# A change to a kernel

A Trainium2 kernel in raw Bass. Each change is traced through the code before it is run; then its result is given, and at the end why.

## The inputs

From the reference program:

~~~python
D_MODEL = 1024
BATCH = 1
SEQ = 256
DEPTH = 2
CHUNK = 64
Q_BLOCK = 128
HEAD_DIM = 64
EPS = 1e-6
ROPE_THETA = 500000.0
ROPE_DIMS = HEAD_DIM // 4
A_HEADS = 4
A_VDIM = 2 * HEAD_DIM
B_HEADS = 8
B_LEFT_CHUNKS = 8
B_BAND = (B_LEFT_CHUNKS + 1) * CHUNK
REL_CLIP = 128
C_HEADS = 8
BRANCH_WIDTH = 512
N_BRANCH = 3
PEER_HEADS = 8
N_KEYS = 128
N_EXPERTS = N_KEYS * N_KEYS
PEER_QDIM = 256
PEER_HALF = PEER_QDIM // 2
PEER_TOPK = 16
PEER_TOKEN_BLOCK = 128
A_QK_W = A_HEADS * 2 * HEAD_DIM
A_V_W = A_HEADS * A_VDIM
B_W = B_HEADS * HEAD_DIM
C_W = C_HEADS * HEAD_DIM
GATE_W = N_BRANCH * D_MODEL
SPLIT_SIZES = (A_QK_W, A_QK_W, A_V_W, B_W, B_W, B_W, C_W, C_W, C_W, GATE_W)
SPLIT_POINTS = tuple(int(v) for v in np.cumsum(SPLIT_SIZES)[:-1])
IN_COLS = sum(SPLIT_SIZES)
kernel_name = 'hybrid_diff_band_stickbreak_peer'
_drawn_inputs = setup_inputs
def setup_inputs(seed: int = 0) -> dict:
    key = jax.random.key(seed)
    ks = jax.random.split(key, 20)
    nrm = lambda k, shape, sc: jax.random.normal(k, shape, jnp.float32) * sc
    gain = lambda k, shape: 1.0 + 0.02 * jax.random.normal(k, shape, jnp.float32)
    return {
        'x': nrm(ks[0], (BATCH, SEQ, D_MODEL), 1.0),
        'norm1_g': gain(ks[1], (DEPTH, D_MODEL)),
        'w_in': nrm(ks[2], (DEPTH, D_MODEL, IN_COLS), D_MODEL ** -0.5),
        'a_qnorm_g': gain(ks[3], (DEPTH, HEAD_DIM)),
        'a_knorm_g': gain(ks[4], (DEPTH, HEAD_DIM)),
        'lam_q1': nrm(ks[5], (DEPTH, HEAD_DIM), 0.1),
        'lam_k1': nrm(ks[6], (DEPTH, HEAD_DIM), 0.1),
        'lam_q2': nrm(ks[7], (DEPTH, HEAD_DIM), 0.1),
        'lam_k2': nrm(ks[8], (DEPTH, HEAD_DIM), 0.1),
        'a_subln_g': gain(ks[9], (DEPTH, A_VDIM)),
        'b_qnorm_g': gain(ks[10], (DEPTH, HEAD_DIM)),
        'b_knorm_g': gain(ks[11], (DEPTH, HEAD_DIM)),
        'b_rel_bias': nrm(ks[12], (DEPTH, B_HEADS, 2 * REL_CLIP + 1), 0.1),
        'w_branch': nrm(ks[13], (DEPTH, N_BRANCH, BRANCH_WIDTH, D_MODEL), BRANCH_WIDTH ** -0.5),
        'w_out': nrm(ks[14], (DEPTH, D_MODEL, D_MODEL), D_MODEL ** -0.5),
        'norm2_g': gain(ks[15], (DEPTH, D_MODEL)),
        'peer_wq': nrm(ks[16], (DEPTH, D_MODEL, PEER_HEADS * PEER_QDIM), D_MODEL ** -0.5),
        'peer_subkeys': nrm(ks[17], (DEPTH, 2, PEER_HEADS, N_KEYS, PEER_HALF), PEER_HALF ** -0.5),
        'peer_u': nrm(ks[18], (DEPTH, N_EXPERTS, D_MODEL), D_MODEL ** -0.5),
        'peer_v': nrm(ks[19], (DEPTH, N_EXPERTS, D_MODEL), PEER_HEADS ** -0.5),
    }
def setup_inputs(seed=0):
    import zlib
    import numpy as np
    out = dict(_drawn_inputs(seed))
    spreads = {}
    factors = {'b_qnorm_g': 4.161, 'b_knorm_g': 4.197}
    for name, (base, spread) in spreads.items():
        noise = np.random.default_rng([zlib.crc32(name.encode()), seed]).standard_normal(out[name].shape)
        drawn = base * np.exp(spread * noise) if base else spread * noise
        out[name] = __import__('jax').numpy.asarray(drawn.astype(out[name].dtype))
    for name, factor in factors.items():
        out[name] = (out[name] * factor).astype(out[name].dtype)
    return out
~~~

## The kernel

This version passes the check below. Parts that the changes do not touch are left out, as marked.

~~~python
import math
from contextlib import ExitStack
import numpy as np
import concourse.bass as bass
from concourse import mybir
D, T, LAYERS = 1024, 256, 2
P = 128
TT = T // P
KC = D // P
HD = 64
A_HEADS, B_HEADS, C_HEADS = 4, 8, 8
PEER_HEADS, KEYS, TOPK = 8, 128, 16
REL = 128
SLOTS, SLOT = 4, 1024
N_QKV, N_GATE, N_BR, N_OUT, N_WQ = 36, 24, 12, 8, 16
N_STREAM = N_QKV + N_GATE + N_BR + N_OUT + N_WQ
PAIRS = KEYS // 2
N_LAYER = N_STREAM + 4 * PAIRS
ROUNDS = N_LAYER // SLOTS
N_USED = 27 + 12 + 6 + 8
UP_ORDER = (2, 1, 0)
EPS = 1e-6
SCALE = HD ** -0.5
NEG = -1e30
C_N1, C_N2, C_SUB, C_LAMI, C_OML, C_COS, C_SIN = 0, 8, 16, 17, 18, 19, 35
C_GAIN, C_LAM = 51, 307
N_PAR = 563
TOK, VV, QKT, GATE, YT, MRG, BIAS, SCR = 0, 6144, 9216, 15360, 21504, 24576, 26624, 28672
ROPE, LAMW, PAR, MASKS = MRG, MRG + 256, SCR + 3072, SCR + 3072 + 608
SRING, PTR, YSQ, YAN, UPT = 0, 1536, 2560, 3584, 4608
PQT, SSB, CAND, EQ, TOPV, TOPI, TOPF, BV, BP, PAB, PABF, BEST_D = (
# ... lines 32 to 34 left out
    def __init__(self, sem, per_layer, start=0):
        self.sem, self.per_layer, self.start = sem, per_layer, start
    def at(self, layer, n):
        return layer * self.per_layer + (self.start + n)
class Count:
    def __init__(self):
        self.n = 0
    def one(self, ins):
        self.n += 1
def build(nc, x_in, stream, w_u, w_v, subk, params, bias_in, out):
    F = mybir.dt.float32
    FR = mybir.dt.float32r
    U32 = mybir.dt.uint32
    ALU = mybir.AluOpType
    ACT = mybir.ActivationFunctionType
    AX = mybir.AxisListType
    ctx = ExitStack()
    with ctx:
        def sb(name, shape, dt=F):
            return ctx.enter_context(nc.sbuf_tensor(name, shape, dt))
        def sem(name):
            return ctx.enter_context(nc.semaphore(name))
        def overlay(*tensors):
            with ExitStack() as region:
                return [region.enter_context(nc.sbuf_tensor(n, shape, dt)) for n, shape, dt in tensors]
# ... lines 60 to 72 left out
        raw = sb("raw", [P, SLOTS, SLOT])
        w_hi = sb("w_hi", [P, SLOTS, SLOT], FR)
        w_lo = sb("w_lo", [P, SLOTS, SLOT], FR)
        hT_hi = sb("hT_hi", [P, KC, T], FR)
        hT_lo = sb("hT_lo", [P, KC, T], FR)
        hot_i, hot_j = overlay(("hot_i", [P, 2, 4, P], F), ("hot_j", [P, 2, 4, P], F))
        wgt_hi, wgt_lo = overlay(("wgt_hi", [P, 2, 512], FR), ("wgt_lo", [P, 2, 512], FR))
        x = sb("x", [P, TT, D])
        route, = overlay(("route", [P, 3, T], F))
        act_h = sb("act_h", [P, 2, 512])
        _, m_hi, m_lo = overlay(("at_tok", [P, TOK + 8], F), ("m_hi", [P, KC, T], FR), ("m_lo", [P, KC, T], FR))
        _, y_hi, y_lo = overlay(("at_qkt", [P, QKT], F), ("y_hi", [P, 3, 4, T], FR), ("y_lo", [P, 3, 4, T], FR))
        arena = sb("arena", [P, KEYS * T])
        ps = ctx.enter_context(nc.psum_tensor("ps", [P, 8, 512], F))
# ... lines 87 to 127 left out
        G = view(0, KEYS, T)
# ... lines 129 to 134 left out
        x_loaded = sem("x_loaded")
        w_loaded = [Signal(sem(f"w_loaded{s}"), ROUNDS * 16) for s in range(SLOTS)]
        hi_ready = Signal(sem("hi_ready"), N_LAYER, SLOTS)
        w_ready = Signal(sem("w_ready"), N_LAYER, SLOTS)
        w_used = Signal(sem("w_used"), N_USED)
        masks_ready = Signal(sem("masks_ready"), 1)
        y_split = Signal(sem("y_split"), 3)
# ... lines 142 to 198 left out
        hot_ready = Signal(sem("hot_ready"), 64)
        g_mm = Signal(sem("g_mm"), 64, 2)
        g_ready = Signal(sem("g_ready"), 64, 4)
        h_mm = Signal(sem("h_mm"), PAIRS, 2)
        gelu_ready = Signal(sem("gelu_ready"), PAIRS, 2)
        wgt_ready = Signal(sem("wgt_ready"), PAIRS, 2)
        v_mm = Signal(sem("v_mm"), PAIRS, 2)
        dve_chain, act_chain, pool_chain = sem("dve_chain"), sem("act_chain"), sem("pool_chain")
        dve_loop = sem("dve_loop")
        seen_sp, seen_dve, seen_pool, seen_pe = sem("seen_sp"), sem("seen_dve"), sem("seen_pool"), sem("seen_pe")
        stored = sem("stored")
        M_CT, M_G0, M_CZ, M_G4, M_G8, M_ABT = 18, 22, 26, 32, 36, 40
        def proj_bank(m):
            return m % 8 if m < 18 else (m - 18) % 4
        def gate_m(g):
            return (M_G0, M_G4, M_G8)[g // 4] + g % 4
        def used(n):
            if n < N_QKV:
                cb, k = n // 4, n % 4
                return (proj_mm, 2 * cb + 2) if k == 3 else (w_used, 3 * cb + k + 1)
            n -= N_QKV
            if n < N_GATE:
                return (proj_mm, gate_m(n // 2) + 1) if n % 2 else (w_used, 27 + n // 2 + 1)
            n -= N_GATE
            if n < N_BR:
                return up_mm, n + 1
            n -= N_BR
            if n < N_OUT:
                return (wout_mm, 2 * (n // 4) + 2) if n % 4 == 3 else (w_used, 39 + 3 * (n // 4) + n % 4 + 1)
            n -= N_OUT
            return (pq_mm, n // 2 + 1) if n % 2 else (w_used, 45 + n // 2 + 1)
        SCORE_BANK = (2, 6)
        def by_head(i):
            return (i % 8) // 4, i % 4
# ... lines 233 to 238 left out
        @block.sync
        def _(sp):
            sp.dma_start(x[:], x_in).then_inc(x_loaded, 16)
            def load(layer, n, slot, source):
                sp.wait_ge(w_ready.sem, w_ready.at(layer, n + 1 - SLOTS))
                sp.sem_inc(seen_sp, 1)
                sp.dma_start(raw[:, slot, :], source).then_inc(w_loaded[slot].sem, 16)
            with sp.Fori(0, LAYERS) as layer:
                with sp.Fori(0, N_STREAM // SLOTS) as r:
                    for k in range(SLOTS):
                        load(layer, r * SLOTS + k, k,
                             stream[bass.ds(layer * N_STREAM + (r * SLOTS + k), 1), :, :].rearrange(
                                 "a p n -> p (a n)"))
                def load_u(j, n, slot):
                    load(layer, n, slot, w_u[bass.ds(layer * KEYS + j, 1), :, :].rearrange("a p n -> p (a n)"))
                def load_v(j, n, slot):
                    load(layer, n, slot, w_v[bass.ds(layer, 1), :, bass.ds(j, 1), :].rearrange(
                        "a p b n -> p (a b n)"))
                for e in range(2):
                    load_u(e, N_STREAM + e, e)
                with sp.Fori(0, PAIRS - 1) as p:
                    for e in range(2):
                        load_u(p * 2 + (2 + e), p * 4 + (N_STREAM + 2 + e), 2 + e)
                    for e in range(2):
                        load_v(p * 2 + e, p * 4 + (N_STREAM + 4 + e), e)
                for e in range(2):
                    load_v(KEYS - 2 + e, N_LAYER - 2 + e, 2 + e)
            sp.wait_ge(layer_done.sem, layer_done.at(LAYERS, 0))
            sp.dma_start(out, x[:]).then_inc(stored, 16)
            sp.wait_ge(stored, 16)
        @block.gpsimd
        def _(pool):
            own = Count()
            def fill(t, value):
                own.one(nc.gpsimd.memset(t, value).then_inc(pool_chain, 1))
            fill(ident[:], 0.0)
            fill(blockmask[:], 0.0)
            fill(half_neg[:], -0.5)
            pool.wait_ge(pool_chain, own.n)
            own.one(nc.gpsimd.affine_select(out=ident[:], in_=ident[:], compare_op=ALU.not_equal, fill=1.0,
                                              base=0, pattern=[[-1, P]], channel_multiplier=1).then_inc(pool_chain, 1))
            own.one(nc.gpsimd.memset(blockmask[0:64, P + 64:2 * P], NEG).then_inc(pool_chain, 1))
            own.one(nc.gpsimd.iota(iota[:], pattern=[[1, P]], base=0, channel_multiplier=0,
                                     allow_small_or_imprecise_dtypes=True).then_inc(pool_chain, 1))
            pool.wait_ge(pool_chain, own.n)
            pool.sem_inc(constants, 1)
            pool.wait_ge(pool_chain, own.n)
            pool.sem_clear(pool_chain)
            own.n = 0
            with pool.Fori(0, LAYERS) as layer:
                pool.wait_ge(layer_done.sem, layer_done.at(layer, 0))
                pool.sem_inc(seen_pool, 1)
                for mask in (ones, strict, below):
                    own.one(nc.gpsimd.memset(mask, 1.0).then_inc(pool_chain, 1))
                pool.wait_ge(pool_chain, own.n)
                own.one(nc.gpsimd.affine_select(out=strict, in_=strict, compare_op=ALU.is_gt, fill=0.0, base=0,
                                                pattern=[[1, P]], channel_multiplier=-1).then_inc(pool_chain, 1))
                nc.gpsimd.affine_select(out=below, in_=below, compare_op=ALU.is_gt, fill=0.0, base=0,
                                        pattern=[[-1, P]], channel_multiplier=1).then_inc(masks_ready.sem, 1)
                def inverse_root(dst, src, count, wait_for, n, ready):
                    pool.wait_ge(wait_for.sem, wait_for.at(layer, n))
                    pool.sem_inc(seen_pool, 1)
                    own.one(nc.gpsimd.tensor_scalar(dst, src, 1.0 / count, EPS, ALU.mult, ALU.add).then_inc(pool_chain, 1))
                    pool.wait_ge(pool_chain, own.n)
                    nc.gpsimd.tensor_tensor(dst, dst, half_neg[:, 0:dst.shape[-1]], ALU.pow
                                            ).then_inc(ready.sem, 1)
                for t in range(TT):
                    inverse_root(rstd[:, t:t + 1], ssq[:, t:t + 1], D, squared, t + 1, rstd_ready)
                pool.wait_ge(bias_loaded.sem, bias_loaded.at(layer, 16))
                pool.sem_inc(seen_pool, 1)
                nc.gpsimd.tensor_tensor(bias[:], bias[:],
                                        blockmask[:].unsqueeze(1).broadcast_to([P, B_HEADS, 2 * P]),
                                        ALU.add).then_inc(bias_ready.sem, 1)
                for i in range(8):
                    inverse_root(qk_rs[:, i, :], qk_ss[:, i, :], HD, ss_ready, i + 1, qkrs_ready)
                for t in range(TT):
                    inverse_root(ya_rs[:, t, :], ya_ss[:, t, :], P, ya_ssr, t + 1, ya_rsr)
                for t in range(TT):
                    inverse_root(rstd[:, t:t + 1], ssq[:, t:t + 1], D, squared, TT + t + 1, rstd_ready)
                pool.wait_ge(pool_chain, own.n)
                pool.sem_clear(pool_chain)
                own.n = 0
        @block.tensor
        def _(pe):
            mm = nc.tensor.matmul
            for s in (h_mm, v_mm, g_mm):
                pe.sem_inc(s.sem, s.start)
            def product(out_, left, right, start, stop, group=False):
                mm(out_, left[0], right[0], start=start, stop=False, skip_group_check=group)
                mm(out_, left[0], right[1], start=False, stop=False, skip_group_check=group)
                return mm(out_, left[1], right[0], start=False, stop=stop, skip_group_check=group)
            pe.wait_ge(constants, 1)
            def transposes(dst, src, count):
                for q in range(count):
                    last = nc.tensor.transpose(dst[:, q * P:(q + 1) * P], src[:, q * P:(q + 1) * P], ident[:])
                return last
            with pe.Fori(0, LAYERS) as layer:
# ... lines 336 to 369 left out
                    def bank_free(t):
                        if 2 * cb + t >= 8:
                            pe.wait_ge(proj_ev.sem, proj_ev.at(layer, 2 * cb + t - 7))
                    by_token((hT_hi, hT_lo), lambda t: proj_bank(2 * cb + t), 4 * cb, proj_mm, bank_free)
                def feature_tile(m, ten, t):
                    transposes(ps[:, proj_bank(m), :], tok[:, ten, t, :], 4).then_inc(proj_mm.sem, 1)
# ... lines 376 to 378 left out
                def gate_tiles(g0):
                    for g in range(g0, g0 + 4):
                        pe.wait_ge(proj_ev.sem, proj_ev.at(layer, gate_m(g) - 3))
                        by_feature(proj_bank(gate_m(g)), N_QKV + 2 * g, proj_mm)
# ... lines 383 to 511 left out
                    last = mm(ps[:, 4 + n, :], ident[:], x[:, n // 2, (n % 2) * 512:(n % 2 + 1) * 512],
                              start=True, stop=False, skip_group_check=True)
                last.then_inc(x_parked.sem, 1)
                for t in range(TT):
                    pe.wait_ge(rt_ready.sem, rt_ready.at(layer, t + 1))
                    transposes(ps[:, t, :], rt_tok[:, t, :, :].rearrange("p a b -> p (a b)"), 3
                               ).then_inc(rtT_mm.sem, 1)
                pe.wait_ge(route_ready.sem, route_ready.at(layer, 2))
                pe.sem_inc(seen_pe, 1)
                with pe.Fori(0, T // 16) as it:
                    for b in range(4):
                        pe.wait_ge(hot_ready.sem, hot_ready.at(layer, it * 4 + (b + 1)))
                        pe.wait_ge(g_ready.sem, g_ready.at(layer, it * 4 + (b - 3)))
                        for q in range(4):
                            last = mm(ps[:, b, q * P:(q + 1) * P], hot_i[:, b % 2, q, :],
                                      hot_j[:, b % 2, q, :], start=True, stop=True)
                        last.then_inc(g_mm.sem, 1)
                def hidden(p, k, slot, n):
                    pe.wait_ge(gelu_ready.sem, gelu_ready.at(layer, p - 1))
                    for e in range(2):
                        pe.wait_ge(w_ready.sem, w_ready.at(layer, n + (e + 1)))
                        for kc in range(KC):
                            last = product(ps[:, k, e * T:(e + 1) * T],
                                           [w[:, slot + e, kc * P:(kc + 1) * P] for w in (w_hi, w_lo)],
                                           [h[:, kc, :] for h in (hT_hi, hT_lo)], start=(kc == 0), stop=(kc == KC - 1))
                    last.then_inc(h_mm.sem, 1)
                def expert_out(p, k, slot, n, final=False):
                    pe.wait_ge(wgt_ready.sem, wgt_ready.at(layer, p + 1))
                    for e in range(2):
                        pe.wait_ge(w_ready.sem, w_ready.at(layer, n + (e + 1)))
                        for t in range(TT):
                            for half in range(2):
                                last = product(ps[:, 4 + 2 * t + half, :],
                                               [w[:, k, e * T + t * P:e * T + (t + 1) * P] for w in (wgt_hi, wgt_lo)],
                                               [w[:, slot + e, half * 512:(half + 1) * 512] for w in (w_hi, w_lo)],
                                               start=False, stop=(final and e == 1), group=True)
                    last.then_inc(v_mm.sem, 1)
                def u_and_v(p, k):
                    hidden(p + 1, 1 - k, 2, p * 4 + (N_STREAM + 2))
                    expert_out(p, k, 0, p * 4 + (N_STREAM + 4))
                pe.wait_ge(g_ready.sem, g_ready.at(layer, 64))
                hidden(0, 0, 0, N_STREAM)
                u_and_v(0, 0)
                with pe.Fori(0, PAIRS // 2 - 1) as it:
                    u_and_v(it * 2 + 1, 1)
                    u_and_v(it * 2 + 2, 0)
                expert_out(PAIRS - 1, 1, 2, N_LAYER - 2, final=True)
        @block.scalar
        def _(act):
            f = nc.scalar.activation
            own = Count()
            for s in (g_ready, gelu_ready, hi_ready):
                act.sem_inc(s.sem, s.start)
            act.wait_ge(x_loaded, 16)
            act.wait_ge(constants, 1)
            with act.Fori(0, LAYERS) as layer:
# ... lines 568 to 570 left out
                act.dma_start(bias[:].rearrange("p a b -> p (a b)"),
                              bias_in[bass.ds(layer, 1), :, :].rearrange("a p n -> p (a n)")).then_inc(bias_loaded.sem, 16)
                def split(n):
                    if n < SLOTS:
                        act.wait_ge(v_mm.sem, v_mm.at(layer, n // 2 - 1))
                    else:
                        sig, count = used(n - SLOTS)
                        act.wait_ge(sig.sem, sig.at(layer, count))
                    w = w_loaded[n % SLOTS]
                    act.wait_ge(w.sem, w.at(layer, 16 * (n // SLOTS + 1)))
                    f(w_hi[:, n % SLOTS, :], raw[:, n % SLOTS, :], ACT.Copy).then_inc(hi_ready.sem, 1)
                def square_sums():
                    for t in range(TT):
                        f(nsq[:, t, :], x[:, t, :], ACT.Square, accum_out=ssq[:, t:t + 1]
                          ).then_inc(squared.sem, 1)
# ... lines 586 to 603 left out
                def take_feature_tile(m, ten, t):
                    act.wait_ge(proj_mm.sem, proj_mm.at(layer, m + 1))
                    f(qkT[:, ten, :, t * P:(t + 1) * P], ps[:, proj_bank(m), :].rearrange("p (a b) -> p a b", a=4),
                      ACT.Copy).then_inc(proj_ev.sem, 1)
# ... lines 608 to 677 left out
                    split(n + SLOTS)
                act.wait_ge(x_mid.sem, x_mid.at(layer, 4))
                square_sums()
                for n in range(N_WQ // 2):
                    if n < 6:
                        for k in range(2):
                            split(N_STREAM - N_WQ + 2 * n + k + SLOTS)
                    act.wait_ge(pq_mm.sem, pq_mm.at(layer, n + 1))
                    f(pqT[:, 2 * n:2 * n + 2, :], ps[:, 4 + n % 4, :].rearrange("p (a b) -> p a b", a=2),
                      ACT.Copy).then_inc(pq_ready.sem, 1)
                for n in range(8):
                    act.wait_ge(s_mm.sem, s_mm.at(layer, n + 1))
                    f(scores[:, n // 4, (n % 4) * 4:(n % 4) * 4 + 4, :],
                      ps[:, n, :].rearrange("p (a b) -> p a b", a=4), ACT.Copy).then_inc(s_ready.sem, 1)
                for t in range(TT):
                    act.wait_ge(best_ready.sem, best_ready.at(layer, t + 1))
                    f(bd[:, t, :], bd[:, t, :], ACT.Exp).then_inc(best_exp.sem, 1)
                    act.wait_ge(rtT_mm.sem, rtT_mm.at(layer, t + 1))
                    f(route[:, :, t * P:(t + 1) * P], ps[:, t, 0:3 * P].rearrange("p (a b) -> p a b", a=3),
                      ACT.Copy).then_inc(route_ready.sem, 1)
                with act.Fori(0, T // 16) as it:
                    for b in range(4):
                        act.wait_ge(g_mm.sem, g_mm.at(layer, it * 4 + (b + 1)))
                        f(G[:, :, bass.ds(it * 16 + b * 4, 4)],
                          ps[:, b, :].rearrange("p (t j) -> p j t", t=4), ACT.Copy
                          ).then_inc(g_ready.sem, 1)
                def split_e(slot, rnd, sig, count):
                    act.wait_ge(sig.sem, sig.at(layer, count))
                    act.wait_ge(w_loaded[slot].sem, w_loaded[slot].at(layer, rnd * 16 + 16))
                    f(w_hi[:, slot, :], raw[:, slot, :], ACT.Copy).then_inc(hi_ready.sem, 1)
                def experts(p, k, first=False):
                    rnd = p + N_STREAM // SLOTS
                    for e in range(2):
                        sig, count = used(N_STREAM - 2 + e) if first else (h_mm, p + 1)
                        split_e(2 + e, rnd, sig, count)
                    act.wait_ge(h_mm.sem, h_mm.at(layer, p + 1))
                    act.wait_ge(wgt_ready.sem, wgt_ready.at(layer, p - 1))
                    f(act_h[:, k, :], ps[:, k, :], ACT.Gelu).then_inc(gelu_ready.sem, 1)
                    for e in range(2):
                        sig, count = (h_mm, 1) if first else (v_mm, p)
                        split_e(e, rnd + 1, sig, count)
                for e in range(2):
                    split_e(e, N_STREAM // SLOTS, *used(N_STREAM - SLOTS + e))
                experts(0, 0, first=True)
                with act.Fori(0, PAIRS // 2 - 1) as it:
                    for k in range(2):
                        experts(it * 2 + (k + 1), 1 - k)
                for e in range(2):
                    split_e(2 + e, ROUNDS - 1, h_mm, PAIRS)
                act.wait_ge(h_mm.sem, h_mm.at(layer, PAIRS))
                f(act_h[:, 1, :], ps[:, 1, :], ACT.Gelu).then_inc(gelu_ready.sem, 1)
                act.wait_ge(act_chain, own.n)
                act.sem_clear(act_chain)
                own.n = 0
        @block.vector
        def _(dve):
# ... lines 734 to 739 left out
            with dve.Fori(0, LAYERS) as layer:
                def split(n):
                    for i in n:
                        dve.wait_ge(hi_ready.sem, hi_ready.at(layer, i + 1))
                        v.tensor_tensor(w_lo[:, i % SLOTS, :], raw[:, i % SLOTS, :],
                                        w_hi[:, i % SLOTS, :].bitcast(F), ALU.subtract).then_inc(w_ready.sem, 1)
# ... lines 746 to 957 left out
                def top(values, best, where_):
                    for r, vals_ in enumerate(values):
                        own.one(v.max(best[r][:, 0:8], vals_).then_inc(dve_chain, 1))
                    dve.wait_ge(dve_chain, own.n)
                    for r, vals_ in enumerate(values):
                        own.one(v.max_index(where_[r][:, 0:8], best[r][:, 0:8], vals_).then_inc(dve_chain, 1))
                    dve.wait_ge(dve_chain, own.n)
                    for r, vals_ in enumerate(values):
                        own.one(v.match_replace(vals_, best[r][:, 0:8], vals_, -3.0e38).then_inc(dve_chain, 1))
                    dve.wait_ge(dve_chain, own.n)
                    for r, vals_ in enumerate(values):
                        own.one(v.max(best[r][:, 8:16], vals_).then_inc(dve_chain, 1))
                    dve.wait_ge(dve_chain, own.n)
                    for r, vals_ in enumerate(values):
                        own.one(v.max_index(where_[r][:, 8:16], best[r][:, 8:16], vals_).then_inc(dve_chain, 1))
                    dve.wait_ge(dve_chain, own.n)
                for t in range(TT):
                    dve.wait_ge(s_ready.sem, s_ready.at(layer, 4 * (t + 1)))
                    dve.sem_inc(seen_dve, 1)
                    top([scores[:, t, ch, :] for ch in range(16)], [topv[:, t, ch, :] for ch in range(16)],
# ... lines 978 to 985 left out
                    v.tensor_tensor(bd[:, t, :].rearrange("p (h k) -> p h k", h=8), bestv[:, t, :, :],
                                    bestv[:, t, :, 0:1].broadcast_to([P, 8, 16]), ALU.subtract
                                    ).then_inc(best_ready.sem, 1)
                    own.one(v.tensor_scalar(pab[:, 0, :, :], bestp[:, t, :, :], 4, None, ALU.logical_shift_right).then_inc(dve_chain, 1))
                    own.one(v.tensor_scalar(pab[:, 1, :, :], bestp[:, t, :, :], 15, None, ALU.bitwise_and).then_inc(dve_chain, 1))
                    dve.wait_ge(dve_chain, own.n)
                    own.one(v.tensor_copy(pabf[:], pab[:]).then_inc(dve_chain, 1))
# ... lines 993 to 999 left out
                    for s, e in ((0, eq), (1, eq2)):
                        own.one(v.tensor_tensor(e[:], e[:], keys[:, :, s, :].unsqueeze(2).broadcast_to([P, 8, 16, 16]),
                                                  ALU.mult).then_inc(dve_chain, 1))
                    dve.wait_ge(dve_chain, own.n)
                    for s, e in ((0, eq), (1, eq2)):
                        own.one(v.tensor_reduce(rt_tok[:, t, s, :].rearrange("p (h k) -> p h k", h=8), e[:], AX.X,
                                                  ALU.add).then_inc(dve_chain, 1))
                    dve.wait_ge(best_exp.sem, best_exp.at(layer, t + 1))
                    if t:
                        dve.wait_ge(rt_ready.sem, rt_ready.at(layer, t))
                    own.one(v.tensor_reduce(gsum[:], bd[:, t, :].rearrange("p (h k) -> p h k", h=8), AX.X, ALU.add).then_inc(dve_chain, 1))
# ... lines 1011 to 1014 left out
                                    bd[:, t, :].rearrange("p (h k) -> p h k", h=8),
                                    ginv[:].unsqueeze(2).broadcast_to([P, 8, 16]), ALU.mult
                                    ).then_inc(rt_ready.sem, 1)
                dve.wait_ge(x_parked.sem, x_parked.at(layer, 1))
                dve.sem_inc(seen_dve, 1)
                dve.wait_ge(route_ready.sem, route_ready.at(layer, 2))
                dve.sem_inc(seen_dve, 1)
                with dve.Fori(0, T // 16) as it:
                    for b in range(4):
                        dve.wait_ge(g_mm.sem, g_mm.at(layer, it * 4 + (b - 1)))
                        dve.sem_inc(seen_dve, 1)
                        for q in range(4):
# ... lines 1027 to 1030 left out
                                                   ALU.is_equal)
                        last.then_inc(hot_ready.sem, 1)
                def split_e(n, slot):
                    dve.wait_ge(hi_ready.sem, hi_ready.at(layer, n + 1))
                    v.tensor_tensor(w_lo[:, slot, :], raw[:, slot, :], w_hi[:, slot, :].bitcast(F), ALU.subtract
                                    ).then_inc(w_ready.sem, 1)
                def weigh(p, k, at):
                    dve.wait_ge(gelu_ready.sem, gelu_ready.at(layer, p + 1))
                    a = act_h[:, k, :].rearrange("p (a b) -> p a b", a=2)
                    v.tensor_tensor(a, a, G[:, at, :], ALU.mult).then_inc(dve_loop, 1)
                    dve.wait_ge(dve_loop, 1)
                    dve.sem_inc(seen_dve, 1)
                    dve.wait_ge(v_mm.sem, v_mm.at(layer, p - 1))
                    v.tensor_copy(wgt_hi[:, k, :], act_h[:, k, :]).then_inc(dve_loop, 1)
                    dve.wait_ge(dve_loop, 2)
                    dve.sem_clear(dve_loop)
                    v.tensor_tensor(wgt_lo[:, k, :], act_h[:, k, :], wgt_hi[:, k, :].bitcast(F), ALU.subtract
                                    ).then_inc(wgt_ready.sem, 1)
                def experts(p, k, at):
                    for e in range(2):
                        split_e(p * 4 + (N_STREAM + 2 + e), 2 + e)
                    weigh(p, k, at)
                    for e in range(2):
                        split_e(p * 4 + (N_STREAM + 4 + e), e)
                dve.wait_ge(g_ready.sem, g_ready.at(layer, 64))
                dve.sem_inc(seen_dve, 1)
                for e in range(2):
                    split_e(N_STREAM + e, e)
                experts(0, 0, slice(0, 2))
                with dve.Fori(0, PAIRS // 2 - 1) as it:
                    for k in range(2):
                        experts(it * 2 + (k + 1), 1 - k, bass.ds(it * 4 + 2 * (k + 1), 2))
                for e in range(2):
                    split_e(N_LAYER - 2 + e, 2 + e)
                weigh(PAIRS - 1, 1, slice(KEYS - 2, KEYS))
                dve.wait_ge(v_mm.sem, v_mm.at(layer, PAIRS))
                v.tensor_copy(x[:].rearrange("p t (a b) -> p (t a) b", a=2), ps[:, 4:8, :]
                              ).then_inc(layer_done.sem, 1)
# ... lines 1069 to 1071 left out
def kernel(x, norm1_g, w_in, a_qnorm_g, a_knorm_g, lam_q1, lam_k1, lam_q2, lam_k2, a_subln_g, b_qnorm_g,
# ... lines 1073 to 1075 left out
    L = LAYERS
    f32 = np.float32
    def arr(a):
        return np.asarray(a)
    def chunk_pairs(w, blocks):
        return w.reshape(L, 4, 2, P, blocks, 512).transpose(0, 4, 1, 3, 2, 5).reshape(L, 4 * blocks, P, SLOT)
    def columns(w):
        n = w.shape[-1] // P
        return w.reshape(L, KC, P, n, P).transpose(0, 3, 2, 1, 4).reshape(L, n, P, SLOT)
# ... lines 1085 to 1092 left out
    w_u = arr(peer_u).reshape(L, P, KEYS, KC, P).transpose(0, 2, 4, 3, 1).reshape(L * KEYS, P, SLOT)
    w_v = arr(peer_v).reshape(L, P, KEYS, SLOT)
    subk = arr(peer_subkeys).transpose(0, 4, 2, 1, 3).reshape(L, P, 16 * P)
    def everywhere(a):
        return np.broadcast_to(a[:, None, :], (L, P, a.shape[-1]))
# ... lines 1098 to 1101 left out
    def table(a):
        return np.broadcast_to(a.astype(f32).reshape(TT, P, 8).transpose(1, 0, 2).reshape(1, P, 16), (L, P, 16))
# ... lines 1104 to 1119 left out
    args = [nc.dram_tensor(k, a.shape, mybir.dt.from_np(a.dtype), kind="ExternalInput").ap()
            for k, a in arrays.items()]
    out = nc.dram_tensor("out_0", (P, TT, D), mybir.dt.float32, kind="ExternalOutput").ap()
# ... lines 1123 to 1126 left out
~~~

## The check

Each version is built for the chip and then run in the instruction-level simulator with its race detector on. The run must end, and the outputs must be finite and agree with the reference within bounds. A version can fail by a data race, a semaphore race, a deadlock, NaN or inf, wrong values, a read of memory that it has not written, or a refusal by the build. The simulator fills memory that was never written with NaN and refuses most reads of bytes that still belong to an earlier tile.

## Change 1, to the kernel above

~~~diff
--- before.py
+++ after.py
@@ -15,7 +15,12 @@
 N_QKV, N_GATE, N_BR, N_OUT, N_WQ = 36, 24, 12, 8, 16
 N_STREAM = N_QKV + N_GATE + N_BR + N_OUT + N_WQ
 PAIRS = KEYS // 2
+EARLY = 20
+LATE = PAIRS - EARLY
+N_EARLY = 2 * EARLY
 N_LAYER = N_STREAM + 4 * PAIRS
+N_DVE = N_LAYER - N_EARLY
+N_V = N_STREAM + 4 * LATE
 ROUNDS = N_LAYER // SLOTS
 N_USED = 27 + 12 + 6 + 8
 UP_ORDER = (2, 1, 0)
@@ -75,10 +80,11 @@
         w_lo = sb("w_lo", [P, SLOTS, SLOT], FR)
         hT_hi = sb("hT_hi", [P, KC, T], FR)
         hT_lo = sb("hT_lo", [P, KC, T], FR)
+        g_part_b = sb("g_part_b", [P, 2 * EARLY, 4])
         hot_i, hot_j = overlay(("hot_i", [P, 2, 4, P], F), ("hot_j", [P, 2, 4, P], F))
         wgt_hi, wgt_lo = overlay(("wgt_hi", [P, 2, 512], FR), ("wgt_lo", [P, 2, 512], FR))
         x = sb("x", [P, TT, D])
-        route, = overlay(("route", [P, 3, T], F))
+        route, g_part_a = overlay(("route", [P, 3, T], F), ("g_part_a", [P, 2 * EARLY, 4], F))
         act_h = sb("act_h", [P, 2, 512])
         _, m_hi, m_lo = overlay(("at_tok", [P, TOK + 8], F), ("m_hi", [P, KC, T], FR), ("m_lo", [P, KC, T], FR))
         _, y_hi, y_lo = overlay(("at_qkt", [P, QKT], F), ("y_hi", [P, 3, 4, T], FR), ("y_lo", [P, 3, 4, T], FR))
@@ -135,7 +141,12 @@
         x_loaded = sem("x_loaded")
         w_loaded = [Signal(sem(f"w_loaded{s}"), ROUNDS * 16) for s in range(SLOTS)]
         hi_ready = Signal(sem("hi_ready"), N_LAYER, SLOTS)
-        w_ready = Signal(sem("w_ready"), N_LAYER, SLOTS)
+        w_ready = Signal(sem("w_ready"), N_DVE, SLOTS)
+        early_ready = Signal(sem("early_ready"), N_EARLY)
+        early_mm = Signal(sem("early_mm"), EARLY)
+        early_gelu = Signal(sem("early_gelu"), EARLY, 2)
+        part_ready = Signal(sem("part_ready"), 64)
+        part_used = Signal(sem("part_used"), 64, 2)
         w_used = Signal(sem("w_used"), N_USED)
         masks_ready = Signal(sem("masks_ready"), 1)
         y_split = Signal(sem("y_split"), 3)
@@ -199,8 +210,8 @@
         hot_ready = Signal(sem("hot_ready"), 64)
         g_mm = Signal(sem("g_mm"), 64, 2)
         g_ready = Signal(sem("g_ready"), 64, 4)
-        h_mm = Signal(sem("h_mm"), PAIRS, 2)
-        gelu_ready = Signal(sem("gelu_ready"), PAIRS, 2)
+        h_mm = Signal(sem("h_mm"), LATE, 2)
+        gelu_ready = Signal(sem("gelu_ready"), LATE, 2)
         wgt_ready = Signal(sem("wgt_ready"), PAIRS, 2)
         v_mm = Signal(sem("v_mm"), PAIRS, 2)
         dve_chain, act_chain, pool_chain = sem("dve_chain"), sem("act_chain"), sem("pool_chain")
@@ -239,30 +250,43 @@
         @block.sync
         def _(sp):
             sp.dma_start(x[:], x_in).then_inc(x_loaded, 16)
-            def load(layer, n, slot, source):
-                sp.wait_ge(w_ready.sem, w_ready.at(layer, n + 1 - SLOTS))
+            def load(layer, n, slot, source, early=False):
+                if early:
+                    sp.wait_ge(early_ready.sem, early_ready.at(layer, n))
+                else:
+                    sp.wait_ge(w_ready.sem, w_ready.at(layer, n))
                 sp.sem_inc(seen_sp, 1)
                 sp.dma_start(raw[:, slot, :], source).then_inc(w_loaded[slot].sem, 16)
             with sp.Fori(0, LAYERS) as layer:
                 with sp.Fori(0, N_STREAM // SLOTS) as r:
                     for k in range(SLOTS):
-                        load(layer, r * SLOTS + k, k,
+                        load(layer, r * SLOTS + (k + 1 - SLOTS), k,
                              stream[bass.ds(layer * N_STREAM + (r * SLOTS + k), 1), :, :].rearrange(
                                  "a p n -> p (a n)"))
-                def load_u(j, n, slot):
-                    load(layer, n, slot, w_u[bass.ds(layer * KEYS + j, 1), :, :].rearrange("a p n -> p (a n)"))
+                def load_u(j, n, slot, early=False):
+                    load(layer, n, slot, w_u[bass.ds(layer * KEYS + j, 1), :, :].rearrange("a p n -> p (a n)"), early)
                 def load_v(j, n, slot):
                     load(layer, n, slot, w_v[bass.ds(layer, 1), :, bass.ds(j, 1), :].rearrange(
                         "a p b n -> p (a b n)"))
+                for i in range(SLOTS):
+                    load_u(2 * LATE + i, N_STREAM + i + 1 - SLOTS, i)
+                with sp.Fori(1, N_EARLY // SLOTS) as r:
+                    for i in range(SLOTS):
+                        load_u(r * SLOTS + (2 * LATE + i), r * SLOTS + (i + 1 - SLOTS), i, early=True)
+                for i in range(SLOTS):
+                    load_u(i, N_EARLY + i + 1 - SLOTS, i, early=True)
                 for e in range(2):
-                    load_u(e, N_STREAM + e, e)
-                with sp.Fori(0, PAIRS - 1) as p:
+                    load_v(e, N_STREAM + 1 + e, e)
+                with sp.Fori(1, LATE - 1) as p:
                     for e in range(2):
-                        load_u(p * 2 + (2 + e), p * 4 + (N_STREAM + 2 + e), 2 + e)
+                        load_u(p * 2 + (2 + e), p * 4 + (N_STREAM - 1 + e), 2 + e)
                     for e in range(2):
-                        load_v(p * 2 + e, p * 4 + (N_STREAM + 4 + e), e)
+                        load_v(p * 2 + e, p * 4 + (N_STREAM + 1 + e), e)
                 for e in range(2):
-                    load_v(KEYS - 2 + e, N_LAYER - 2 + e, 2 + e)
+                    load_v(2 * LATE - 2 + e, N_V - 5 + e, 2 + e)
+                with sp.Fori(0, N_EARLY // SLOTS) as r:
+                    for i in range(SLOTS):
+                        load_v(r * SLOTS + (2 * LATE + i), r * SLOTS + (N_V + i + 1 - SLOTS), i)
             sp.wait_ge(layer_done.sem, layer_done.at(LAYERS, 0))
             sp.dma_start(out, x[:]).then_inc(stored, 16)
             sp.wait_ge(stored, 16)
@@ -285,6 +309,7 @@
             pool.wait_ge(pool_chain, own.n)
             pool.sem_clear(pool_chain)
             own.n = 0
+            pool.sem_inc(part_used.sem, part_used.start)
             with pool.Fori(0, LAYERS) as layer:
                 pool.wait_ge(layer_done.sem, layer_done.at(layer, 0))
                 pool.sem_inc(seen_pool, 1)
@@ -315,6 +340,19 @@
                     inverse_root(ya_rs[:, t, :], ya_ss[:, t, :], P, ya_ssr, t + 1, ya_rsr)
                 for t in range(TT):
                     inverse_root(rstd[:, t:t + 1], ssq[:, t:t + 1], D, squared, TT + t + 1, rstd_ready)
+                with pool.Fori(0, N_EARLY // SLOTS) as r:
+                    for i in range(SLOTS):
+                        pool.wait_ge(hi_ready.sem, hi_ready.at(layer, r * SLOTS + (N_STREAM + i + 1)))
+                        pool.sem_inc(seen_pool, 1)
+                        nc.gpsimd.tensor_tensor(w_lo[:, i, :], raw[:, i, :], w_hi[:, i, :].bitcast(F), ALU.subtract
+                                                ).then_inc(early_ready.sem, 1)
+                with pool.Fori(0, T // 16) as it:
+                    for b in range(4):
+                        pool.wait_ge(part_ready.sem, part_ready.at(layer, it * 4 + (b + 1)))
+                        pool.sem_inc(seen_pool, 1)
+                        early = G[:, 2 * LATE:KEYS, bass.ds(it * 16 + b * 4, 4)]
+                        nc.gpsimd.tensor_tensor(early, early, (g_part_a, g_part_b)[b % 2][:], ALU.mult
+                                                ).then_inc(part_used.sem, 1)
                 pool.wait_ge(pool_chain, own.n)
                 pool.sem_clear(pool_chain)
                 own.n = 0
@@ -512,10 +550,22 @@
                     last = mm(ps[:, 4 + n, :], ident[:], x[:, n // 2, (n % 2) * 512:(n % 2 + 1) * 512],
                               start=True, stop=False, skip_group_check=True)
                 last.then_inc(x_parked.sem, 1)
+                with pe.Fori(0, EARLY // 2) as r:
+                    for k in range(2):
+                        pe.wait_ge(early_gelu.sem, early_gelu.at(layer, r * 2 + (k - 1)))
+                        for e in range(2):
+                            pe.wait_ge(early_ready.sem, early_ready.at(layer, r * SLOTS + (2 * k + e + 1)))
+                            for kc in range(KC):
+                                last = product(ps[:, 2 + k, e * T:(e + 1) * T],
+                                               [w[:, 2 * k + e, kc * P:(kc + 1) * P] for w in (w_hi, w_lo)],
+                                               [h[:, kc, :] for h in (hT_hi, hT_lo)], start=(kc == 0),
+                                               stop=(kc == KC - 1))
+                        last.then_inc(early_mm.sem, 1)
                 for t in range(TT):
                     pe.wait_ge(rt_ready.sem, rt_ready.at(layer, t + 1))
                     transposes(ps[:, t, :], rt_tok[:, t, :, :].rearrange("p a b -> p (a b)"), 3
                                ).then_inc(rtT_mm.sem, 1)
+                pe.wait_ge(early_gelu.sem, early_gelu.at(layer, EARLY))
                 pe.wait_ge(route_ready.sem, route_ready.at(layer, 2))
                 pe.sem_inc(seen_pe, 1)
                 with pe.Fori(0, T // 16) as it:
@@ -552,15 +602,20 @@
                 pe.wait_ge(g_ready.sem, g_ready.at(layer, 64))
                 hidden(0, 0, 0, N_STREAM)
                 u_and_v(0, 0)
-                with pe.Fori(0, PAIRS // 2 - 1) as it:
+                with pe.Fori(0, LATE // 2 - 1) as it:
                     u_and_v(it * 2 + 1, 1)
                     u_and_v(it * 2 + 2, 0)
-                expert_out(PAIRS - 1, 1, 2, N_LAYER - 2, final=True)
+                expert_out(LATE - 1, 1, 2, N_V - 2)
+                with pe.Fori(0, EARLY // 2 - 1) as it:
+                    for k in range(2):
+                        expert_out(it * 2 + (LATE + k), k, 2 * k, it * SLOTS + (N_V + 2 * k))
+                expert_out(PAIRS - 2, 0, 0, N_DVE - 4)
+                expert_out(PAIRS - 1, 1, 2, N_DVE - 2, final=True)
         @block.scalar
         def _(act):
             f = nc.scalar.activation
             own = Count()
-            for s in (g_ready, gelu_ready, hi_ready):
+            for s in (g_ready, gelu_ready, hi_ready, early_gelu):
                 act.sem_inc(s.sem, s.start)
             act.wait_ge(x_loaded, 16)
             act.wait_ge(constants, 1)
@@ -678,10 +733,17 @@
                     split(n + SLOTS)
                 act.wait_ge(x_mid.sem, x_mid.at(layer, 4))
                 square_sums()
+                def split_e(slot, rnd, sig, count):
+                    act.wait_ge(sig.sem, sig.at(layer, count))
+                    act.wait_ge(w_loaded[slot].sem, w_loaded[slot].at(layer, rnd * 16 + 16))
+                    f(w_hi[:, slot, :], raw[:, slot, :], ACT.Copy).then_inc(hi_ready.sem, 1)
                 for n in range(N_WQ // 2):
                     if n < 6:
                         for k in range(2):
                             split(N_STREAM - N_WQ + 2 * n + k + SLOTS)
+                    if n == 7:
+                        for e in range(2):
+                            split_e(e, N_STREAM // SLOTS, *used(N_STREAM - SLOTS + e))
                     act.wait_ge(pq_mm.sem, pq_mm.at(layer, n + 1))
                     f(pqT[:, 2 * n:2 * n + 2, :], ps[:, 4 + n % 4, :].rearrange("p (a b) -> p a b", a=2),
                       ACT.Copy).then_inc(pq_ready.sem, 1)
@@ -689,26 +751,48 @@
                     act.wait_ge(s_mm.sem, s_mm.at(layer, n + 1))
                     f(scores[:, n // 4, (n % 4) * 4:(n % 4) * 4 + 4, :],
                       ps[:, n, :].rearrange("p (a b) -> p a b", a=4), ACT.Copy).then_inc(s_ready.sem, 1)
-                for t in range(TT):
+                def early_pair(q, k, rnd, first=False):
+                    for e in range(2):
+                        sig, count = used(N_STREAM - 2 + e) if first else (early_mm, q)
+                        split_e(2 * (1 - k) + e, rnd, sig, count)
+                    act.wait_ge(early_mm.sem, early_mm.at(layer, q + 1))
+                    f(G[:, bass.ds(q * 2 + 2 * LATE, 2), :] if not first else G[:, 2 * LATE:2 * LATE + 2, :],
+                      ps[:, 2 + k, :].rearrange("p (a b) -> p a b", a=2), ACT.Gelu).then_inc(early_gelu.sem, 1)
+                def early_pairs(q0, count):
+                    with act.Fori(0, count // 2) as r:
+                        for k in range(2):
+                            early_pair(r * 2 + (q0 + k), 1 - k, r + (N_STREAM // SLOTS + (q0 + k + 1) // 2))
+                def exponents(t):
                     act.wait_ge(best_ready.sem, best_ready.at(layer, t + 1))
                     f(bd[:, t, :], bd[:, t, :], ACT.Exp).then_inc(best_exp.sem, 1)
+                early_pair(0, 0, N_STREAM // SLOTS, first=True)
+                early_pairs(1, EARLY // 2)
+                exponents(0)
+                early_pairs(EARLY // 2 + 1, EARLY // 2 - 2)
+                exponents(1)
+                for e in range(2):
+                    split_e(e, (N_STREAM + N_EARLY) // SLOTS, early_mm, EARLY - 1)
+                act.wait_ge(early_mm.sem, early_mm.at(layer, EARLY))
+                f(G[:, KEYS - 2:KEYS, :], ps[:, 3, :].rearrange("p (a b) -> p a b", a=2), ACT.Gelu
+                  ).then_inc(early_gelu.sem, 1)
+                for t in range(TT):
                     act.wait_ge(rtT_mm.sem, rtT_mm.at(layer, t + 1))
                     f(route[:, :, t * P:(t + 1) * P], ps[:, t, 0:3 * P].rearrange("p (a b) -> p a b", a=3),
                       ACT.Copy).then_inc(route_ready.sem, 1)
                 with act.Fori(0, T // 16) as it:
                     for b in range(4):
                         act.wait_ge(g_mm.sem, g_mm.at(layer, it * 4 + (b + 1)))
-                        f(G[:, :, bass.ds(it * 16 + b * 4, 4)],
-                          ps[:, b, :].rearrange("p (t j) -> p j t", t=4), ACT.Copy
+                        act.wait_ge(part_used.sem, part_used.at(layer, it * 4 + (b - 1)))
+                        tokens = ps[:, b, :].rearrange("p (t j) -> p j t", t=4)
+                        f((g_part_a, g_part_b)[b % 2][:], tokens[:, 2 * LATE:KEYS, :], ACT.Copy
+                          ).then_inc(part_ready.sem, 1)
+                        f(G[:, 0:2 * LATE, bass.ds(it * 16 + b * 4, 4)], tokens[:, 0:2 * LATE, :], ACT.Copy
                           ).then_inc(g_ready.sem, 1)
-                def split_e(slot, rnd, sig, count):
-                    act.wait_ge(sig.sem, sig.at(layer, count))
-                    act.wait_ge(w_loaded[slot].sem, w_loaded[slot].at(layer, rnd * 16 + 16))
-                    f(w_hi[:, slot, :], raw[:, slot, :], ACT.Copy).then_inc(hi_ready.sem, 1)
+                FIRST = (N_STREAM + N_EARLY) // SLOTS
                 def experts(p, k, first=False):
-                    rnd = p + N_STREAM // SLOTS
+                    rnd = p + FIRST
                     for e in range(2):
-                        sig, count = used(N_STREAM - 2 + e) if first else (h_mm, p + 1)
+                        sig, count = (early_mm, EARLY) if first else (h_mm, p + 1)
                         split_e(2 + e, rnd, sig, count)
                     act.wait_ge(h_mm.sem, h_mm.at(layer, p + 1))
                     act.wait_ge(wgt_ready.sem, wgt_ready.at(layer, p - 1))
@@ -716,16 +800,18 @@
                     for e in range(2):
                         sig, count = (h_mm, 1) if first else (v_mm, p)
                         split_e(e, rnd + 1, sig, count)
-                for e in range(2):
-                    split_e(e, N_STREAM // SLOTS, *used(N_STREAM - SLOTS + e))
                 experts(0, 0, first=True)
-                with act.Fori(0, PAIRS // 2 - 1) as it:
+                with act.Fori(0, LATE // 2 - 1) as it:
                     for k in range(2):
                         experts(it * 2 + (k + 1), 1 - k)
                 for e in range(2):
-                    split_e(2 + e, ROUNDS - 1, h_mm, PAIRS)
-                act.wait_ge(h_mm.sem, h_mm.at(layer, PAIRS))
+                    split_e(2 + e, FIRST + LATE - 1, h_mm, LATE)
+                act.wait_ge(h_mm.sem, h_mm.at(layer, LATE))
                 f(act_h[:, 1, :], ps[:, 1, :], ACT.Gelu).then_inc(gelu_ready.sem, 1)
+                with act.Fori(0, EARLY // 2) as it:
+                    for k in range(2):
+                        for e in range(2):
+                            split_e(2 * k + e, it + (FIRST + LATE), v_mm, it * 2 + (LATE - 1 + k))
                 act.wait_ge(act_chain, own.n)
                 act.sem_clear(act_chain)
                 own.n = 0
@@ -971,7 +1057,7 @@
                     for r, vals_ in enumerate(values):
                         own.one(v.max_index(where_[r][:, 8:16], best[r][:, 8:16], vals_).then_inc(dve_chain, 1))
                     dve.wait_ge(dve_chain, own.n)
-                for t in range(TT):
+                def choose(t):
                     dve.wait_ge(s_ready.sem, s_ready.at(layer, 4 * (t + 1)))
                     dve.sem_inc(seen_dve, 1)
                     top([scores[:, t, ch, :] for ch in range(16)], [topv[:, t, ch, :] for ch in range(16)],
@@ -986,6 +1072,7 @@
                     v.tensor_tensor(bd[:, t, :].rearrange("p (h k) -> p h k", h=8), bestv[:, t, :, :],
                                     bestv[:, t, :, 0:1].broadcast_to([P, 8, 16]), ALU.subtract
                                     ).then_inc(best_ready.sem, 1)
+                def places(t):
                     own.one(v.tensor_scalar(pab[:, 0, :, :], bestp[:, t, :, :], 4, None, ALU.logical_shift_right).then_inc(dve_chain, 1))
                     own.one(v.tensor_scalar(pab[:, 1, :, :], bestp[:, t, :, :], 15, None, ALU.bitwise_and).then_inc(dve_chain, 1))
                     dve.wait_ge(dve_chain, own.n)
@@ -1004,6 +1091,7 @@
                     for s, e in ((0, eq), (1, eq2)):
                         own.one(v.tensor_reduce(rt_tok[:, t, s, :].rearrange("p (h k) -> p h k", h=8), e[:], AX.X,
                                                   ALU.add).then_inc(dve_chain, 1))
+                def weights(t):
                     dve.wait_ge(best_exp.sem, best_exp.at(layer, t + 1))
                     if t:
                         dve.wait_ge(rt_ready.sem, rt_ready.at(layer, t))
@@ -1015,6 +1103,12 @@
                                     bd[:, t, :].rearrange("p (h k) -> p h k", h=8),
                                     ginv[:].unsqueeze(2).broadcast_to([P, 8, 16]), ALU.mult
                                     ).then_inc(rt_ready.sem, 1)
+                choose(0)
+                places(0)
+                choose(1)
+                weights(0)
+                places(1)
+                weights(1)
                 dve.wait_ge(x_parked.sem, x_parked.at(layer, 1))
                 dve.sem_inc(seen_dve, 1)
                 dve.wait_ge(route_ready.sem, route_ready.at(layer, 2))
@@ -1031,7 +1125,7 @@
                                                    ALU.is_equal)
                         last.then_inc(hot_ready.sem, 1)
                 def split_e(n, slot):
-                    dve.wait_ge(hi_ready.sem, hi_ready.at(layer, n + 1))
+                    dve.wait_ge(hi_ready.sem, hi_ready.at(layer, n + (N_EARLY + 1)))
                     v.tensor_tensor(w_lo[:, slot, :], raw[:, slot, :], w_hi[:, slot, :].bitcast(F), ALU.subtract
                                     ).then_inc(w_ready.sem, 1)
                 def weigh(p, k, at):
@@ -1057,12 +1151,27 @@
                 for e in range(2):
                     split_e(N_STREAM + e, e)
                 experts(0, 0, slice(0, 2))
-                with dve.Fori(0, PAIRS // 2 - 1) as it:
+                with dve.Fori(0, LATE // 2 - 1) as it:
                     for k in range(2):
                         experts(it * 2 + (k + 1), 1 - k, bass.ds(it * 4 + 2 * (k + 1), 2))
                 for e in range(2):
-                    split_e(N_LAYER - 2 + e, 2 + e)
-                weigh(PAIRS - 1, 1, slice(KEYS - 2, KEYS))
+                    split_e(N_V - 2 + e, 2 + e)
+                weigh(LATE - 1, 1, slice(2 * LATE - 2, 2 * LATE))
+                dve.wait_ge(part_used.sem, part_used.at(layer, 64))
+                dve.sem_inc(seen_dve, 1)
+                with dve.Fori(0, EARLY // 2) as it:
+                    for k in range(2):
+                        at = bass.ds(it * 4 + (2 * LATE + 2 * k), 2)
+                        dve.wait_ge(v_mm.sem, v_mm.at(layer, it * 2 + (LATE + k - 1)))
+                        v.tensor_copy(wgt_hi[:, k, :].rearrange("p (a b) -> p a b", a=2), G[:, at, :]
+                                      ).then_inc(dve_loop, 1)
+                        dve.wait_ge(dve_loop, 1)
+                        dve.sem_clear(dve_loop)
+                        v.tensor_tensor(wgt_lo[:, k, :].rearrange("p (a b) -> p a b", a=2), G[:, at, :],
+                                        wgt_hi[:, k, :].bitcast(F).rearrange("p (a b) -> p a b", a=2), ALU.subtract
+                                        ).then_inc(wgt_ready.sem, 1)
+                        for e in range(2):
+                            split_e(it * SLOTS + (N_V + 2 * k + e), 2 * k + e)
                 dve.wait_ge(v_mm.sem, v_mm.at(layer, PAIRS))
                 v.tensor_copy(x[:].rearrange("p t (a b) -> p (t a) b", a=2), ps[:, 4:8, :]
                               ).then_inc(layer_done.sem, 1)
~~~

### Trace

1. The hunks, in order.
 - Constants: EARLY 20, LATE 44, N_EARLY 40, N_LAYER 352, N_DVE 312, N_V 272.
 - Memory: `g_part_b` [P,40,4] alone; `g_part_a` of that shape overlaid after `route`.
 - Semaphores: `w_ready` 312 per layer; `early_ready`, `early_mm`, `early_gelu`, `part_ready`, `part_used` are new; `h_mm` and `gelu_ready` 44 per layer.
 - SP: loads 40 early U tiles, the late U/V tiles, then early V.
 - Pool: early `w_lo` subtracts, then products into G.
 - PE: 20 early pairs in banks 2 and 3; the late loop shortened; an early-V tail.
 - ACT: early splits and Gelus into G; the `ps` copy divided between a part buffer and G; the V tail.
 - DVE: `choose`, `places`, `weights`; hi index shifted by 40; a tail from G.

2. SP slots. Early r=1, i=0 waits `early_ready` 1, which is slot 0 of r=0. Middle r=5, i=2 waits 19, slot 2 of r=4. Last r=9, i=3 waits 36. Late U 0..3 wait 37..40. V pair 0 waits `w_ready` 97 and 98, for U indices 96 and 97. At p=1, U pair 2 waits 99 and 100, for U pair 1 at indices 98 and 99. V of pair 43 waits 267 and 268 (U pair 43 is at 266 and 267). Early V begins at 269; V of pair 42 is index 268. In layer 1 the first wait is tile 309 of layer 0, index 308, slot 0. All match, granted that `w_ready.start` is still incremented in unprinted lines.

3. ACT rounds. A slot has 24 stream rounds, 10 early, 44 late and 10 early-V rounds: 88 = ROUNDS. `early_pair(1,1)` splits slots 0,1 at round 25 after `early_mm` 1; `early_pair(11,1)` uses 24+6=30; `early_pair(18,0)` uses 33 on slots 2,3. Late U starts at 34 = FIRST. V of pair 43 is round 77, the tail 78..87. The tail at it=0, k=0 waits `v_mm` 43, when pair 42 has left slots 0,1. hi_ready order: early 96..135, late U from 136, matching DVE's `n + (N_EARLY + 1)` with n=96.

4. Can Pool's subtract race PE or the next reload? Pool waits hi_ready, and that split waited for PE's last use of the slot. SP reloads after `early_ready`. ACT rewrites `w_hi` after `early_mm`, which follows PE's wait on `early_ready`. The operands are SBUF only, each core on its own partitions, so no PSUM rule of the Trainium skill is touched. Closed.

5. PSUM. Early pair k uses bank 2+k and waits `early_gelu` for two pairs back. The first use must follow score copies of banks 2 and 3; x parking in banks 4..7 precedes it, but its waits are in lines left out. Transposes use banks 0 and 1. The hot matmuls use banks 0..3 and follow `early_gelu.at(layer, EARLY)`. From early pair to hot loop the banks are ordered.

6. Could the moved exponents deadlock? `exponents(0)` waits `best_ready`, from `choose(0)`, which needs only scores. `weights(0)` waits `best_exp` 1. PE finishes the early pairs before waiting `rt_ready`; beside the `exponents` calls between them, ACT's early pairs need only Pool, SP, PE and DVE's work ahead of `choose(0)`. ACT splits pair q+1 before taking pair q. No cycle. Whether G from float 88*256=22528 overlaps the routing scratch rests on offsets in left-out lines.

7. Tail in DVE. `wgt_hi` at p=44+2*it+k waits `v_mm` p-1, so its buffer k=p%2 has been drained by pair p-2. `dve_loop` goes 0 to 1 and is cleared. G early is read after `part_used.at(layer, 64)`: all 64 Pool products. Closed.

8. Pool's G products. ACT's Gelu results reach G before PE's wait on `early_gelu` 20, then `g_mm`, then ACT's part copy, then `part_ready`. Pool therefore reads written bytes.

9. The part buffers. ACT waits `part_used.at(layer, it * 4 + (b - 1))`, start 2. For part index m = 4*it+b, the wait asks for m-1 finished parts, that is up to index m-2, the same buffer's previous user. m=0: 1 of 2 starting counts, free. m=31: 30 parts. m=63: 62 parts, indices 0..61. Reuse between parts is correct. Next layer, m=0 asks 63 parts, including index 62, which is enough for `g_part_a`; m=1 asks all 64, which covers `g_part_b`.

10. Who else owns the bytes of `g_part_a`? `overlay` leaves its ExitStack on return, so the region is released, and `act_h = sb("act_h", [P, 2, 512])` is allocated next. Bytes per partition: `route` 0..3071, `g_part_a` 3072..3711, `act_h` 0..4095. `act_h[:, 0, :]` is 0..2047 and `act_h[:, 1, :]` is 2048..4095. So `act_h[:, 1, :]` covers all of `g_part_a`. The same nesting puts hot_i and wgt over x, which explains why x is parked in PSUM.

11. Is Pool's last read of `g_part_a` ordered before ACT's first write of `act_h[:, 1, :]`? The last read is index 62 (it=15, b=2). ACT's final `part_used` wait, at m=63, covers 0..61 only. ACT then runs `experts(0, 0, first=True)`, which writes half 0, over `route`. Next is `experts(1, 1)`, whose Gelu writes bytes 2048..4095. Its waits are `h_mm` 2, `w_loaded`, and `wgt_ready.at(layer, 0)`, the starting value.

12. Could another engine carry Pool's completion to ACT? `h_mm` 2 comes from PE's `hidden(1, 1, ...)`, which waits `g_ready` 64 earlier, `gelu_ready.at(layer, 0)` and `w_ready` 99 and 100. `g_ready` is ACT's own. `w_ready` is DVE's, after hi_ready, again ACT's. DVE waits `part_used` 64 only after `weigh(LATE - 1, ...)`. SP waits `w_ready` there. Pool's `early_ready` is complete before part 0 is taken, so it says nothing of part 62. Nothing printed after index 62 waits on Pool before that Gelu. DVE's in-place product on `act_h[:, 1, :]` at p=1 is equally unordered with the read. The engines run independently and order only through semaphores, as the Trainium skill's architecture page states, so the likely long gap in time is not an order.

13. `g_part_b` has its own storage, so index 63 meets no such reuse; it is also Pool's later wait that DVE takes at the tail. `g_part_a` half 0 is not touched by its bytes.

14. Weighing. Counts, rounds, slots and banks agree where printed. The one open access is Pool's `tensor_tensor` reading `g_part_a` for index 62 against ACT's Gelu into `act_h[:, 1, :]` at p=1, and DVE's product on it, each layer. Missing order holds on every schedule, while wrong data needs a very slow Pool, so a race report is met first. Left-out scratch offsets could only add another fault. Forecast: data race.

Verdict before the run: it fails with a data race (chance of passing: 13 in 100).

### Result

The version failed with a data race.

~~~text
RaceCondition: Single-core race (core 0)
WRITE(act_h) without proper synchronization with prior op READ(g_part_a) which is Pool instruction #148, but this WRITE is only synchronized with Pool instructions through #147.
Prior Instruction I-687 :  PL TensorTensor out=[dt.float32@arena_set:R[Pool_tmp_692][[32768, 128], [256, 40], [1, 4]]] in=[dt.float32@arena_set:R[Pool_tmp_692][[32768, 128], [256, 40], [1, 4]], dt.float32@g_part_a_set:[[160, 128], [1, 160]]] op=AluOpType.mult  update:S[part_used]++1
Current Instruction I-5414 : ACT Activation wait:S[wgt_ready]>=R[Activation_tmp_5411] out=[dt.float32@act_h_set+512:[[1024, 128], [1, 512]]] in=[dt.float32@ps_set+512:[[4096, 128], [1, 512]], 0, 1, 0] func=ActivationFunctionType.Gelu  update:S[gelu_ready]++1
~~~

## Trying a fix

Steps 10 to 12 of the trace found this. I-687 is Pool's product reading `g_part_a` for index 62, its #148; I-5414 is the Gelu into `act_h[:, 1, :]` (`act_h_set+512`), synchronized only through #147. ACT needs a `part_used` wait before `experts`.

~~~diff
--- before.py
+++ after.py
@@ -789,4 +789,5 @@
                         f(G[:, 0:2 * LATE, bass.ds(it * 16 + b * 4, 4)], tokens[:, 0:2 * LATE, :], ACT.Copy
                           ).then_inc(g_ready.sem, 1)
+                act.wait_ge(part_used.sem, part_used.at(layer, 64))
                 FIRST = (N_STREAM + N_EARLY) // SLOTS
                 def experts(p, k, first=False):
~~~

The wait needs all 64 Pool products, so index 62 precedes every Gelu into `act_h`, and DVE's products follow those Gelus. Pool's last product needs only `part_ready` 64, already issued by ACT, so no cycle arises; the next increments follow `layer_done`. No space is added. What remains is a second fault hidden behind this one, in the late loop, the tail or layer 1; the counts recounted there agree. Chance of passing: 84 in 100.

The patched version passed the check.

The passing run confirms that the missing order was ACT's wait for Pool and that no cycle or hidden fault follows; the patched version was not run on a chip. It cures the fault. What it gives up is some overlap: ACT holds its splits from U pair 1 on, and every late Gelu, until Pool has finished its products; the splits of U pair 0 come before the wait. `part_used.at(layer, 63)`, or a wait placed just before the first Gelu into `act_h[:, 1, :]`, should also do, but no run tested either.

## Why change 1 failed

The rule that decides the case is that a read on one engine and a later write of the same bytes on another need a semaphore path between them. It comes from the code and the message, with the statement of the Trainium skill's page "Trainium Architecture — The Big Picture" that engines synchronize only through semaphores.

In the original kernel the same Gelu had only `route` beneath it, whose printed users were done by then, and Pool read nothing there.

A chip has no order either; Pool would have to lag across two `hidden` products, so whether the bytes would actually be damaged is unclear, and no run on a chip tested it.

The trace in hindsight. Steps 9 to 12 decided it: the count of 62 products at m=63, the byte ranges of the overlay, and the search for any path carrying Pool's completion to ACT. They hold, recounted. Step 13 writes `g_part_a` half 0 where half 0 of `act_h` is meant. Steps 5 and 6 left open the bank waits and the scratch offsets below G in left-out lines, and step 2 the `w_ready` starting increment; the run of the patched version found no fault there. The second access named in step 12, DVE's product on `act_h[:, 1, :]`, is ordered in the patched version, since it follows `gelu_ready` and so the new wait.

To carry over. When a change overlays a double buffer on storage that a later phase writes, check that a semaphore path, direct or through another engine, orders the later writer after the last reader: a reuse wait that lags two trips leaves the final reads uncovered.
